# A change to a kernel

A Trainium2 kernel in raw Bass. Each change is traced through the code before it is run; then its result is given, and at the end why.

## The inputs

From the reference program:

~~~python
D_MODEL = 1024
BATCH = 1
SEQ = 512
DEPTH = 1
HEAD_DIM = 64
ATTN_SCALE = HEAD_DIM ** -0.5
SWA_Q_HEADS = 8
SWA_KV_HEADS = 2
SWA_GROUP = SWA_Q_HEADS // SWA_KV_HEADS
SWA_WINDOW = 128
SWA_BLOCK = 128
MOBA_HEADS = 8
MOBA_BLOCK = 256
MOBA_TOPK = 3
MOBA_Q_CHUNK = 32
NUM_BUCKETS = 32
MAX_EXACT = NUM_BUCKETS // 2
MAX_DISTANCE = 2048
N_ATTN_HEADS = SWA_Q_HEADS + MOBA_HEADS
SWA_Q_W = SWA_Q_HEADS * HEAD_DIM
SWA_KV_W = SWA_KV_HEADS * HEAD_DIM
MOBA_W = MOBA_HEADS * HEAD_DIM
N_BRANCHES = 2
IN_WIDTHS = (SWA_Q_W, SWA_KV_W, SWA_KV_W, MOBA_W, MOBA_W, MOBA_W, D_MODEL, D_MODEL)
IN_TOTAL = SWA_Q_W + 2 * SWA_KV_W + 3 * MOBA_W + N_BRANCHES * D_MODEL
D_FF = 4 * D_MODEL
N_MOD = 6
RMS_EPS = 1e-6
DEPTH_2 = 2
N_EVEN = (DEPTH_2 + 1) // 2
N_ODD = DEPTH_2 // 2
MIX_W = D_MODEL
A_WIDTH = MIX_W // 2
A_GROUPS = 8
A_GDIM = A_WIDTH // A_GROUPS
CHUNK = 128
B_WIDTH = MIX_W // 2
B_HEADS = 8
B_HDIM = B_WIDTH // B_HEADS
QBLOCK = 128
C_HEADS = 4
C_V = MIX_W // C_HEADS
def setup_inputs(seed=0):
    out = dict(first_inputs(seed))
    for name, value in second_inputs(seed + 1).items():
        if name != "x":
            out[name + "_2"] = value
    return out
def setup_inputs(seed=0):
    import zlib
    import numpy as np
    out = dict(_drawn_inputs(seed))
    spreads = {}
    factors = {'norm1_g': 7.591,
     'norm2_g': 2.879,
     'attn_sinks': 64.0,
     'sg_ln_g_2': 4.029,
     'sg_ln_b_2': 8.0,
     'sb_q_norm_g_2': 6.675,
     'sb_k_norm_g_2': 6.704,
     'od_conv_b_2': 8.0,
     'od_i_b_2': 64.0,
     'od_out_norm_g_2': 3.662}
    for name, (base, spread) in spreads.items():
        noise = np.random.default_rng([zlib.crc32(name.encode()), seed]).standard_normal(out[name].shape)
        drawn = base * np.exp(spread * noise) if base else spread * noise
        out[name] = jnp.asarray(drawn.astype(out[name].dtype))
    for name, factor in factors.items():
        out[name] = (out[name] * factor).astype(out[name].dtype)
    return out
~~~

## The kernel

This version passes the check below. Parts that the changes do not touch are left out, as marked.

~~~python
import itertools
from contextlib import ExitStack
import numpy as np
import concourse.bass as bass
from concourse import mybir
P = 128
S = 512
KT = 8
F32 = mybir.dt.float32
F32R = mybir.dt.float32r
ALU = mybir.AluOpType
ACT = mybir.ActivationFunctionType
# ... lines 13 to 17 left out
ARENA_N = 16800
COLS = {}
_at = 0
for _name, _n in (("ada_b", 48), ("norm1", 8), ("norm2", 8), ("final", 8), ("mix0", 8), ("mix1", 8),
# ... lines 22 to 31 left out
FIRST = [("qa", n) for n in range(4)] + [("ka", 0), ("va", 0)]
# ... lines 33 to 49 left out
def chunk_plan():
    def columns(*ks):
        return [("ada", k + d) for k in ks for d in (8, 0)]
    plan = columns(0) + FIRST[:2] + columns(1) + FIRST[2:] + columns(2, 3, 4, 5, 6) + [("vb", 0)] + columns(7)
    plan += [("vb", c) for c in (1, 2, 3)]
    late = iter([("ada", j) for j in range(16, 48)])
# ... lines 56 to 62 left out
    def mlp(tag):
        out = []
        for b in range(4):
# ... lines 66 to 74 left out
            elif (tag, b - 1) in FAST:
# ... lines 76 to 91 left out
PLAN = chunk_plan()
PARK = [("ada", k + d) for k in range(1, 7) for d in (8, 0)]
PLACES = (6656, 7680, 8704, 9728, 10752, 11776, 0, 1024, 2560, 3584, 4608, 5632)
def quarter(key):
    return key[1] % 10 if key[0] in ("m0b", "m1b", "m2b") else None
def block_of(key):
    return key[0][:2], key[1] // (10 if key[0][2:] == "b" else 8)
def ring_plan():
    turn, free, fast = {}, {}, False
    at, used, last, tail = 0, [0] * NRAW, [None] * NRAW, 0
    for key in PLAN:
        q = quarter(key)
        if key in PARK or (q is not None and q < 6):
            if q == 5:
                free[key], last[NRAW - 1] = last[NRAW - 1], key
            continue
        if key[0][2:] == "i" and block_of(key) in FAST:
            fast = True
        elif key[0][:2] not in TAGS:
# ... lines 111 to 113 left out
        at = slot + 1
        free[key], last[slot] = last[slot], key
        used[slot] += 1
        turn[key] = (slot, used[slot])
    return turn, free
def split_plan():
    out = []
    for key in PLAN:
        if key[0] == "ada" or quarter(key) is not None:
            continue
        out.append(key)
        tag, blk = key[0][:2], key[1] // 8
        if key[0][2:] == "i" and (tag, blk) in FAST and key[1] % 8 == FF[7]:
# ... lines 127 to 129 left out
SPLITS = split_plan()
NO = {key: n for n, key in enumerate(SPLITS)}
ADAS = [key for key in PLAN if key[0] == "ada"]
# ... lines 133 to 135 left out
ADA_NO = {key: n for n, key in enumerate(ADAS)}
# ... lines 137 to 163 left out
EARLY_KEYS = [("m0i", FF[j]) for j in range(EARLY)]
# ... lines 165 to 214 left out
def build(nc, W, X, CV, PAR, CON, OH, BAND, LNG, LNB, SGB, SGW, RB, OUT):
    scr = nc.dram_tensor("bias_scratch", (16, 640), F32)
    with ExitStack() as ctx:
        def sb(name, shape, dt=F32):
            return ctx.enter_context(nc.sbuf_tensor(name, shape, dt))
        sem = Sems(lambda name: ctx.enter_context(nc.semaphore(name)))
        A, B = [[sb(f"R{b}{p}", [P, KT, S], F32R) for p in "hl"] for b in range(2)]
# ... lines 222 to 225 left out
        XT = sb("XT", [P, KT, S])
# ... lines 227 to 234 left out
        ARENA = sb("ARENA", [P, ARENA_N])
        HX = nc.alloc_sbuf_tensor_at("HX", [P, 6144], F32R, offset=nc.sbuf_base - 4 * ARENA_N)
        Z = [ARENA[:, 6144 + 1024 * n:7168 + 1024 * n] for n in range(4)]
        BP = [ARENA[:, 12288 + 1024 * n:13312 + 1024 * n] for n in range(4)]
        TX = [CSB[:], RAW[:, NRAW - 1, :]]
        PSB = [ctx.enter_context(nc.psum_tensor(f"ps{i}", [P, S], F32)) for i in range(8)]
        def ps(b, lo=0, hi=S):
            return PSB[b][:, lo:hi]
        def pc(name, j=0):
            return par[:, COLS[name][0] + j:COLS[name][0] + j + 1]
# ... lines 245 to 259 left out
        class Arena:
            def __init__(self):
                self.at = 0
            def take(self, *shape):
                n = 1
                for d in shape:
                    n *= d
                v = ARENA[:, self.at:self.at + n]
                self.at += n
                assert self.at <= ARENA_N, self.at
                if len(shape) == 2:
                    v = v.rearrange("p (a b) -> p a b", b=shape[1])
                return v
        ones1, ident = cc("ones")[:, 0:1], cc("ident")
        xs = ARENA[:, 2560:6656].rearrange("p (a b) -> p a b", b=S)
        nrs = NS[:, 7, 0:4]
        ar = Arena()
        QA, KA, QB, KB = ar.take(4, S), ar.take(1, S), ar.take(4, S), ar.take(4, S)
        VA, VB = ar.take(4, 128), ar.take(4, S)
        TR, ER, PT = ar.take(2, S), ar.take(3, 1280), ar.take(2, 1280)
        sm, nsk = ar.take(4, 32), ar.take(8)
        ERS = [ER[:, z, :] for z in range(3)] + [TMP[:].rearrange("p a b -> p (a b)")[:, 0:1280]]
        GB = Arena().take(8, S)
# ... lines 283 to 288 stand in the diff
        VG = ar.take(4, S)
        LG, LB = CSB[:, 0:512], CSB[:, 512:1024]
        SQ2 = CSB[:, 0:512]
        SW, SBT, st = ar.take(8, 128), ar.take(4, 128), ar.take(4, 16)
        ar.at = at0
        stay1, PTE = ar.take(1280), ar.take(2, 1280)
        ar.at = at0 + 3840
        TAKE, stay0, band, HNEG = ar.take(2, 1280), ar.take(1280), ar.take(512), ar.take(32)
        STAY = [stay0, stay1]
        QKE = [(QE if m % 2 == 0 else KE)[:, m // 2, :] for m in range(8)]
        ar = Arena()
        QK, VO, OG, NMB = ar.take(8, S), ar.take(16, 257), ar.take(2, S), ar.take(4, S)
        HTR = [ar.take(4, 256), CSB[:].rearrange("p (a b) -> p a b", b=256)]
        LI, FX = CSB[:, 0:512], CSB[:, 512:1024]
        T2, acol, emc, cs8 = ar.take(S), ar.take(16), ar.take(16), ar.take(2, 32)
        at0 = ar.at
        CT = ar.take(2, 516)
        ar.at = at0
        WR = ar.take(2, 1280)
        SHIFT = CSB[:, 512:512 + 128 * EARLY]
# ... lines 309 to 316 left out
        def mod_col(j):
            return mod[:, j:j + 1]
        def raw(key):
            if key in PARK:
                m = PARK.index(key)
                return ARENA[:, PLACES[m]:PLACES[m] + 1024], f"park{m // 2}", 32
            q = quarter(key)
            if q is not None and q < 6:
                return (BP[q] if q < 4 else TX[q - 4]), f"park{q}", 32 + 16 * (FB[block_of(key)] + 1)
            if key in TURN:
                slot, turn = TURN[key]
                return RAW[:, slot, :], f"raw{slot}", 16 * turn
            tag, blk, p, c = key[0][:2], key[1] // 14, key[1] % 14 // 2, key[1] % 2
            made = 8 * FB[tag, blk]
            name = PRODUCTS[p][1]
            if name in ("B11", "B22", "B21"):
                return raw((tag + "b", 10 * blk + {"B11": 0, "B22": 8, "B21": 6}[name] + c))
            if name == "T2":
                return TX[c], "tadd", made + 3 + c
            if name == "T3":
                return BP[c], "tadd", made + 5 + c
            if name == "T1":
                return BP[2 + c], "tadd", made + 1 + c
            return TX[c], "tadd", made + 7 + c
# ... lines 341 to 358 left out
        def sync(e):
            for i in range(len(PLAN)):
                key = PLAN[i]
                if i == 2:
                    for k in range(0, KT, 2):
                        e.dma_start(XT[:, k:k + 2, :].rearrange("p k s -> p (k s)"),
                                    X[:, S * k:S * k + 2 * S]).then_inc(sem[f"d_x{k}"], 16)
                (tag, blk), q = block_of(key), quarter(key)
                if q is not None and q < 5 and (tag, blk - 1) in FAST:
                    e.wait_ge(sem["w_lo"], split_of(tag, blk - 1, (3, 4, 5)[q // 2], q % 2) + 1)
                elif q == 0 and tag == "m1":
                    e.wait_ge(sem["u_lo"], 4)
                    e.wait_ge(sem["o_lo"], 12)
                elif q == 0 and tag == "m0":
                    e.wait_ge(sem["br_lo"], 8)
                elif q == 4 and tag == "m0":
                    e.wait_ge(sem["shift"], 4)
                elif q == 0:
                    e.wait_ge(sem["ol"], 8)
                before = BEFORE.get(key)
                if before is not None:
                    if before[0] == "ada":
                        e.wait_ge(sem["ada"], ADA_NO[before] + 1)
                    elif quarter(before) == 5:
                        e.wait_ge(sem["w_lo"], split_of(*block_of(before), 5, 1) + 1)
                    elif quarter(before) in (6, 7):
                        e.wait_ge(sem["tadd"], 8 * FB[block_of(before)] + 1 + quarter(before))
                    elif quarter(before) is not None:
# ... lines 387 to 391 left out
                if key == PARK[8]:
                    e.wait_ge(sem["ss"], 1)
                dst, there, _ = raw(key)
                e.dma_start(dst, W[i]).then_inc(sem[there], 16)
# ... lines 396 to 404 left out
        free = {}
        def tensor(e):
            def open_bank(b):
                for name, v in free.pop(b, ()):
                    e.wait_ge(sem[name], v)
# ... lines 410 to 413 left out
            def gemm(jobs, x, ready=None, mid=None, mid_at=5, ks=range(KT)):
                for at, k in enumerate(ks):
                    if at == mid_at and mid is not None:
                        mid()
                    for key, b, after in jobs:
                        n = NO[key]
# ... lines 420 to 426 left out
                        t = three(b, WH[:, s, w], WL[:, s, w], x[0][:, k, :], x[1][:, k, :], at == 0, at == KT - 1)
                        if at == KT - 1:
                            t.then_inc(sem["mm"])
                for key, b, after in jobs:
                    free[b] = (after,)
            def vgemm_part(tag, c0, c, x, banks, after):
# ... lines 433 to 435 left out
                for tt, b in enumerate(banks):
                    if c == 0:
                        open_bank(b)
                    for kk in range(2):
                        k = 2 * c + kk
                        last = k == KT - 1
# ... lines 442 to 448 left out
                        elif last:
# ... lines 450 to 452 left out
            def token_sums(sq, c0, first=True, last=True):
                for tt in range(4):
                    t = e.matmul(PSB[6][:, c0 + tt:c0 + tt + 1], sq[:, 128 * tt:128 * tt + 128], ones1,
# ... lines 456 to 459 left out
                    t = e.transpose(ps(b, 128 * tt, 128 * tt + 128), spread_col(cols[:, tt:tt + 1], P), ident)
                t.then_inc(sem[done])
            def sums(i):
                e.wait_ge(sem["ssq"], SSQ[i + 1])
                open_bank(6)
                token_sums(SQ, 0).then_inc(sem["ss"])
                free[6] = (("rs", RS[i] + 1),)
            def sums_wide(i):
                e.wait_ge(sem["ssq"], SSQ[i + 1])
                open_bank(7)
                e.matmul(ps(7), cc("ones"), SQ[:], start=True, stop=True).then_inc(sem["ss"])
                free[7] = (("sqrt", NORM[i] + 1),)
            def bring(i):
                e.wait_ge(sem["rs"], RS[i] + 2)
                open_bank(7)
                spread(NS[:, i, 0:4], 7, "spr")
                free[7] = (("rb", BRING[i]),)
            def condition():
                e.wait_ge(sem["cs"], 1)
                e.wait_ge(sem["d_c"], 16)
# ... lines 480 to 485 stand in the diff
            def norm_start():
                e.wait_ge(sem["d_con"], 16)
                for at, times in ((2, 2), (3, 2), (4, 2), (5, 2), (6, 1)):
                    e.wait_ge(sem["ssq"], at)
# ... lines 490 to 503 stand in the diff
                    for n in ns:
# ... lines 505 to 510 stand in the diff
                            t.then_inc(sem["mm"])
                            free[n] = (("qkv", n + 1),)
                for ns in ((0, 1), (2,), (3,), (4,), (5,)):
                    part(ns, 0)
                    part(ns, 1)
                for k in range(2, 7):
                    part(range(6), k)
                part((0, 1, 2), 7)
                part((3, 4, 5), 7)
                vgemm_part("vb", 0, 0, A, VBANKS, ("tok", 0))
                e.wait_ge(sem["d_oh"], 48)
                for n, (lo, hi) in enumerate(((0, 512), (512, 640))):
                    open_bank(2 + n)
                    e.matmul(PSB[2 + n][0:16, 0:hi - lo], rbt[0:32, :], oh[0:32, lo:hi],
                             start=True, stop=True).then_inc(sem["vb_ps"])
                    free[2 + n] = (("vb_sb", n + 1),)
                vgemm_part("vb", 0, 1, A, VBANKS, ("tok", 0))
                e.wait_ge(sem["qkv"], 6)
# ... lines 529 to 535 stand in the diff
                kind, c = heads(j)[0], j % 4
                b, c0, w, _ = score_at(j, e_, i)
                q, k = (QA[:, c, :], KA[:, 0, :]) if kind == "s" else (QB[:, c, :], KB[:, c, :])
                k0 = max(0, 128 * (i - 1)) if kind == "s" else 0
                r = slice(64 * e_, 64 * e_ + 64)
                e.matmul(ps(b, c0, c0 + w), q[r, 128 * i:128 * i + 128], k[r, k0:k0 + w],
                         start=True, stop=True).then_inc(sem["qk"])
            def scores(j):
                if j == 0:
                    e.wait_ge(sem["qkv"], 5)
                if j >= 4:
                    e.wait_ge(sem["side"], j + 1)
                if j < 4:
                    for i in range(4):
                        if i % 2 == 0:
                            open_bank(2 + i // 2)
                            open_bank(4 + i // 2)
                        score(j, 0, i)
                        score(j, 1, i)
                else:
                    for b in (2, 4):
# ... lines 557 to 576 left out
                        for jj in range(1 if i == 0 else 2):
                            c0 = SPT[i] - (0 if half == 0 else SPT[2]) + 128 * jj
                            t = e.transpose(ps(b, c0, c0 + 128), E[:, 256 * i + 128 * jj:256 * i + 128 * jj + 128],
                                            ident)
                    t.then_inc(sem["tr"])
                    free[b] = (("ptA", turned(j) + m + 1),)
            def turn_moba(j):
                groups = [(2, ((0, 0),)), (3, ((0, 1), (0, 3))), (4, ((1, 0),)), (5, ((1, 1), (1, 3))),
                          (7, ((0, 2), (1, 2)))]
                for m, (b, parts) in enumerate(groups):
                    open_bank(b)
                    c0 = 0
                    for e_, jb in parts:
                        for i in range(jb, 4):
                            at = MOFF[i] + 128 * jb
                            t = e.transpose(ps(b, c0, c0 + 128), ERS[2 * (j % 2) + e_][:, at:at + 128], ident)
                            c0 += 128
                    t.then_inc(sem["tr"])
                    free[b] = (("ptA", turned(j) + m + 1),)
            def values(j):
# ... lines 597 to 603 stand in the diff
                if kind == "s":
                    for i in range(4):
                        js = [0] if i == 0 else [i - 1, i]
                        for m, jb in enumerate(js):
                            for e_ in range(2):
                                at = SPT[i] + 128 * m
                                t = e.matmul(PSB[6][64 * e_:64 * e_ + 64, 128 * i:128 * i + 128],
                                             VA[:, jb, 64 * e_:64 * e_ + 64], PT[:, e_, at:at + 128],
                                             start=(m == 0), stop=(m == len(js) - 1))
                else:
                    for jb in range(4):
                        for e_, h in enumerate(hs):
                            t = e.matmul(PSB[6][64 * e_:64 * e_ + 64, 128 * jb:512], VB[:, jb, 64 * h:64 * h + 64],
                                         PT[:, e_, MPT[jb]:MPT[jb] + WID[jb]], start=(jb == 0), stop=(jb == 3))
                t.then_inc(sem["pv"])
                free[6] = (("o_lo", j + 1),)
            def gb(n):
                gemm([(("gb", n), n % 2 if n < 2 else WIDE[n % 4], ("gb", n + 1))], A)
            def attention():
                e.wait_ge(sem["d_con2"], 32)
# ... lines 624 to 644 left out
            def merge():
# ... lines 646 to 659 left out
                for n in range(0, 8):
                    if n == 0:
                        gemm([(("wo", j), WIDE[j], ("res_x", RES["wo"] + j + 1)) for j in range(2)], A, lambda k: ("br_lo", k + 1))
                    elif n > 1:
                        gemm([(("wo", n), WIDE[n % 4], ("res_x", RES["wo"] + n + 1))], A)
            def shift_rows():
                e.wait_ge(sem["w_lo"], NO[EARLY_KEYS[-1]] + 1)
                open_bank(0)
                for j in range(EARLY):
                    src = raw(EARLY_KEYS[j])[0]
                    for k in range(KT):
                        g = k % 4
                        t = e.matmul(PSB[0][32 * g:32 * g + 32, 128 * j:128 * j + 128], spread_col(mod_col(24 + k), 32),
                                     src[:, 128 * k:128 * k + 128], start=(k < 4), stop=(k > 3))
                t.then_inc(sem["shift"])
                free[0] = (("shift", 2),)
            def shift_columns():
                e.wait_ge(sem["shift"], 2)
                open_bank(1)
                for j in range(EARLY):
                    t = e.matmul(PSB[1][:, j:j + 1], SHIFT[:, 128 * j:128 * j + 128], ones1, start=True, stop=True)
# ... lines 681 to 689 left out
            def product(tag, blk, p):
# ... lines 691 to 697 left out
                for c in range(2):
# ... lines 699 to 702 left out
                    for tt, b in enumerate(banks):
# ... lines 704 to 717 left out
                        elif c == 1:
                            t.then_inc(sem["pt"])
                for tt, b in enumerate(banks):
                    if not kept:
                        free[b] = (read_done((tag, blk), p, tt),)
                    elif ends:
# ... lines 724 to 746 left out
            def fast_block(tag, blk, x, ready, norm):
                def job(c):
                    return (tag + "i", 8 * blk + FF[c]), in_bank(tag, blk, c), ("mlp_rr", count(tag, 8 * blk + c))
                for c in range(8):
                    if (tag, blk) == ("m0", 0) and c < EARLY:
# ... lines 752 to 754 left out
                        elif c == 1:
                            shift_columns()
                    elif (tag, blk, c) == ("m0", 0, EARLY):
                        gemm([job(c)], x, lambda k: ("h2_lo", k + 1))
                    elif blk == 0 and c == 0:
                        gemm([job(0), job(1)], x, ready, lambda: token_norm(tag, norm), 3)
                    elif blk or c > 1:
# ... lines 762 to 784 left out
            def head_norm(c):
                b = 2 if c else 7
                open_bank(b)
                for m in (2 * c, 2 * c + 1):
                    e.wait_ge(sem["hsq"], m + 1)
                    for tt in range(4):
                        t = e.matmul(PSB[b][:, 8 * m + 2 * tt:8 * m + 2 * tt + 2],
# ... lines 792 to 803 left out
            def spatial():
                e.wait_ge(sem["sw"], 1)
                for gp in range(4):
                    b = WIDE[(2 + gp) % 4]
                    open_bank(b)
                    for tt in range(4):
                        e.wait_ge(sem["ln2"], 4 * tt + 4)
                        for g in (2 * gp, 2 * gp + 1):
                            r0 = 64 * (g % 2)
                            t = e.matmul(PSB[b][r0:r0 + 64, 128 * tt:128 * tt + 128], VG[:, tt, 64 * g:64 * g + 64],
# ... lines 814 to 853 left out
            def st_values(m):
# ... lines 855 to 859 left out
                for jb in range(4):
                    for e_ in range(2):
                        h = 2 * m + e_
                        t = e.matmul(PSB[6][64 * e_:64 * e_ + 64, 128 * jb:512], VE[:, jb, 64 * h:64 * h + 64],
# ... lines 864 to 950 left out
            def gate_columns():
                e.wait_ge(sem["wgs"], 1)
                open_bank(2)
                for k in range(KT):
                    g, c0 = k % 4, COLS["wg"][0] + 32 * k
                    t = e.matmul(PSB[2][32 * g:32 * g + 32, :], par[:, c0:c0 + 32], XT[:, k, :],
# ... lines 957 to 965 left out
            def odd_out():
                def part(j, ks):
                    n, b = NO["owo", j], owo_bank(j)
                    s = n % NHL
                    for k in ks:
# ... lines 971 to 975 left out
                        t = three(b, WH[:, s, w], WL[:, s, w], G[0][:, k, :], G[1][:, k, :], k == 0, k == KT - 1)
                        if k == KT - 1:
# ... lines 978 to 986 left out
            def odd():
# ... lines 988 to 990 left out
                for o in range(2, 8):
# ... lines 992 to 994 left out
                    elif o == 3:
# ... lines 996 to 1002 left out
                for i in range(4):
                    for c0, src in ((0, LI), (16, FX)):
                        t = e.transpose(PSB[6][:, c0 + 4 * i:c0 + 4 * i + 4], src[0:4, 128 * i:128 * i + 128],
# ... lines 1006 to 1035 left out
        def scalar(e):
            his = iter(range(len(SPLITS)))
            def hi(times=1):
                for n in itertools.islice(his, times):
                    src, there, value = raw(SPLITS[n])
# ... lines 1041 to 1043 left out
                    e.activation(slot(n)[0], src, ACT.Copy).then_inc(sem["w_hi"])
# ... lines 1045 to 1055 left out
                e.wait_ge(sem["hsqrt"], 2 * c + 2)
                e.activation(HNEG[:, 8 * c:8 * c + 8], q, ACT.Copy, scale=-1.0).then_inc(sem["hneg"])
            def sqrt_wide(i):
                e.wait_ge(sem["ss"], NORM[i] + 1)
                e.activation(SQ[:], ps(7), ACT.Sqrt, scale=1.0 / 1024, bias=pc("eps")).then_inc(sem["sqrt"])
            def bring(i):
                e.wait_ge(sem["spr"], SPREAD[i])
                e.activation(SQ[:], ps(7), ACT.Copy).then_inc(sem["rb"])
            def square(i, k, x_done):
                e.wait_ge(sem[x_done[0]], x_done[1])
                if k == 0:
                    e.activation(SQ[:], XT[:, 0, :], ACT.Square).then_inc(sem["sq"])
                    return
                if k > 4:
                    e.wait_ge(sem["ssq"], SSQ[i] + k - 4)
                e.activation(TMP[:, k % 4, :], XT[:, k, :], ACT.Square).then_inc(sem["sq"])
            def fold(k, g, x_done, dst=F):
                e.wait_ge(sem[x_done[0]], x_done[1])
                e.activation(dst[0][:, k, :], XT[:, k, :], ACT.Identity, scale=g).then_inc(sem["fhi"])
            def gain(k):
# ... lines 1076 to 1081 stand in the diff
                e.dma_start(con[:, 0:NCON0], CON[:, 0:NCON0]).then_inc(sem["d_con"], 16)
                e.wait_ge(sem["cs"], 2)
# ... lines 1084 to 1098 stand in the diff
                    e.activation(A[0][:, k, :], TMP[:, k % 4, :], ACT.Identity,
                                 bias=mod_col(k)).then_inc(sem["h1_hi"])
                    if k == 1:
                        hi(3)
                    elif k == 5:
                        hi()
            def keep(key, dst, b, done):
                e.wait_ge(sem["mm"], NO[key] + 1)
                e.activation(dst, ps(b), ACT.Copy).then_inc(sem[done])
            def first_projections():
                keep(("qa", 0), QA[:, 0, :], 0, "qkv")
                keep(("qa", 1), QA[:, 1, :], 1, "qkv")
                hi()
                keep(("qa", 2), QA[:, 2, :], 2, "qkv")
                hi()
                keep(("qa", 3), QA[:, 3, :], 3, "qkv")
                keep(("ka", 0), KA[:, 0, :], 4, "qkv")
# ... lines 1116 to 1122 stand in the diff
                    if tt < 3:
                        e.wait_ge(sem["vmm"], tt + 1)
                    else:
                        e.wait_ge(sem["mm"], NO["vb", 3] + 1)
                    e.activation(VB[:, tt, :], ps(VBANKS[tt]), ACT.Copy).then_inc(sem["tok"])
            def softmax(j):
                for m, (e_, i) in enumerate(tiles(j)):
                    z, (_, _, w, off) = 2 * (j % 2) + e_, score_at(j, e_, i)
                    E = ERS[z][:, off:off + w]
                    e.wait_ge(sem["smx"], 8 * j + m + 1)
                    e.activation(E, E, ACT.Exp, bias=sm[:, z, i:i + 1], scale=-1.0,
                                 accum_out=sm[:, z, 8 + i:9 + i]).then_inc(sem["exp"])
            def sinks(j):
                z = 2 * (j % 2)
                e.wait_ge(sem["dn"], 4 * j + 2)
                e.activation(sm[:, z:z + 2, 16:20], sm[:, z:z + 2, 16:20], ACT.Exp).then_inc(sem["skx"])
            def pt_copy(j, m, dst, src):
                e.wait_ge(sem["tr"], turned(j) + m + 1)
                if m == 0:
                    if j:
# ... lines 1143 to 1145 left out
                e.activation(dst, src, ACT.Copy).then_inc(sem["ptA"])
# ... lines 1147 to 1204 left out
            def norm2():
# ... lines 1206 to 1208 left out
                for k in range(KT):
                    e.wait_ge(sem["nrm1"], k + 1)
                    e.activation(F[0][:, k, :], TMP[:, k % 4, :], ACT.Identity,
                                 bias=mod_col(24 + k)).then_inc(sem["h2_hi"])
                    if k in (1, 5):
                        hi()
            def fast_block(tag, blk, norm):
                at, lows = FB[tag, blk], count_lo(tag, 8 * blk) - 1
                for c in range(8):
# ... lines 1218 to 1222 left out
                    if (tag, blk) == ("m0", 0) and c < EARLY:
                        e.wait_ge(sem["scaled"], c + 1)
                        e.wait_ge(sem["shift"], 4)
                        e.activation(x, x, ACT.Relu, bias=NS[:, 1, c:c + 1]).then_inc(sem["mlp_rr"])
# ... lines 1227 to 1271 left out
            def late_fold(tag, at):
                k = LATE[at]
                e.wait_ge(sem["yx"], ADDED[tag] + (9 + at if tag == "m0" else 5 + at // 2))
                e.activation(F[0][:, k, :], XT[:, k, :], ACT.Identity,
                             scale=gs[:, k:k + 1] if tag == "m0" else pc("mix1", k)).then_inc(sem["fhi"])
            def final_square(at):
# ... lines 1278 to 1280 left out
                elif at < 5:
# ... lines 1282 to 1284 left out
                e.activation(TMP[:, at % 4, :] if at else SQ2, XT[:, k, :], ACT.Square,
                             scale=pc("final", k)).then_inc(sem["sqf"])
# ... lines 1287 to 1336 left out
            def st_copies(m):
                def copy(g, dst, src):
# ... lines 1339 to 1341 left out
                    e.activation(dst, src, ACT.Copy).then_inc(sem["sptA"])
# ... lines 1343 to 1353 left out
            def even():
# ... lines 1355 to 1375 left out
                for tt in range(4):
# ... lines 1377 to 1380 left out
                    e.activation(VE[:, tt, :], ps(EBANKS[tt]), ACT.Identity,
# ... lines 1382 to 1409 left out
                for k in range(8):
                    fold(k, pc("mlp0", k), ("res_x", RES["ewo"] + k + 1))
                    square(3, k, ("res_x", RES["ewo"] + k + 1))
                    hi()
            def conv(o):
                n = OQK[o]
                e.wait_ge(sem["c_rr"], o + 1)
                e.activation(TMP[:, o % 4, :], CT[:, o % 2, 3:515], ACT.Identity, scale=pc("convw", 4 * n + 3),
                             bias=pc("convb", n)).then_inc(sem["cv0"])
            def silu(o):
                e.wait_ge(sem["cv"], 3 * o + 3)
                e.activation(QK[:, OQK[o], :], TMP[:, o % 4, :], ACT.Silu).then_inc(sem["silu"])
# ... lines 1422 to 1424 left out
            def v_odd(half):
                for tt in range(4):
# ... lines 1427 to 1431 left out
                    e.activation(VO[:, at:at + 2, 1:257], blocks(ps((0, 1, 4, 5)[tt]), 2), ACT.Identity,
                                 scale=NS[:, 4, tt:tt + 1]).then_inc(sem["tok"])
            def ml_a(h):
# ... lines 1435 to 1438 left out
                for i in range(4):
                    ac = acol[:, 4 * i + h:4 * i + h + 1]
                    e.activation(WR[:, q, OFF[i]:OFF[i] + 128], TMP[:, j, 128 * i:128 * i + 128], ACT.Exp,
                                 bias=ac).then_inc(sem["wx"])
                    if i < 3:
                        e.activation(WR[:, q, OFF[i] + 128:OFF[i] + WID[i]], NMB[:, h, 128 * (i + 1):512], ACT.Exp,
                                     bias=ac).then_inc(sem["wx"])
# ... lines 1446 to 1468 left out
            def odd():
# ... lines 1470 to 1488 left out
                e.activation(T2, T2, ACT.Ln, bias=1.0).then_inc(sem["gx"])
# ... lines 1490 to 1494 left out
                e.activation(emc, PSB[6][:, 16:32], ACT.Exp).then_inc(sem["em"])
# ... lines 1496 to 1510 left out
                        ml_a(h + 1)
                    e.wait_ge(sem["og_rr"], 2 * h + 1)
                    e.activation(OG[:, 0, :], OG[:, 0, :], ACT.Sigmoid).then_inc(sem["og"])
                    og(2 * h + 1)
                    if h == 3:
                        hi()
                    ml_hi(h)
                hi()
                for k in range(8):
                    fold(k, pc("mlp1", k), ("res_x", RES["owo"] + k + 1))
                    square(5, k, ("res_x", RES["owo"] + k + 1))
                    if k:
                        hi()
            start()
            first_projections()
            attention()
            merge()
            norm2()
            mlp("m0", None)
            even()
            mlp("m1", 3)
# ... lines 1532 to 1538 stand in the diff
                    e.wait_ge(sem["w_hi"], n + 1)
                    e.tensor_tensor(wl, src, r32(wh), ALU.subtract).then_inc(sem["w_lo"])
            def ada():
                key = next(adas)
                j, (src, there, value) = key[1], raw(key)
                c0 = COLS["ada_b"][0] + j
                e.wait_ge(sem[there], value)
                e.tensor_tensor_reduce(src, src, CSB[:], 1.0, par[:, c0:c0 + 1], ALU.mult, ALU.add,
                                       mod_col(j)).then_inc(sem["ada"])
            def scale_shift(k):
                if k < 4:
                    ada()
                ada()
            def mean_eps(i, n):
                e.wait_ge(sem["ss"], NORM[i] + 1)
                e.tensor_scalar(n, PSB[6][:, 0:4], 1.0 / 1024, EPS, ALU.mult, ALU.add).then_inc(sem["rs"])
            def rsqrt(i, n):
                e.wait_ge(sem["sqrt"], NORM[i] + 1)
                e.reciprocal(n, n).then_inc(sem["rs"])
            def sums(i):
                mean_eps(i, NS[:, i, 0:4])
# ... lines 1560 to 1565 left out
            def rest(dst, k, src, hi_done, done):
                e.wait_ge(sem[hi_done[0]], hi_done[1])
                e.tensor_tensor(dst[1][:, k, :], src, r32(dst[0][:, k, :]), ALU.subtract).then_inc(sem[done])
# ... lines 1569 to 1573 left out
                e.tensor_tensor(XT[:, k, :], ps(b), XT[:, k, :], ALU.add).then_inc(sem[done])
            def add_gated(k, b, gate, done):
                e.scalar_tensor_tensor(XT[:, k, :], ps(b), gate, XT[:, k, :], ALU.mult, ALU.add).then_inc(sem[done])
            def start():
                def scaled(k):
                    e.wait_ge(sem["g1"], k + 1)
                    e.scalar_tensor_tensor(TMP[:, k % 4, :], XT[:, k, :], gs[:, 8 + k:9 + k], ps(7), ALU.mult,
                                           ALU.mult).then_inc(sem["nrm0"])
                def shifted_rest(k):
                    e.wait_ge(sem["h1_hi"], k + 1)
                    e.scalar_tensor_tensor(A[1][:, k, :], TMP[:, k % 4, :], mod_col(k), r32(A[0][:, k, :]), ALU.add,
                                           ALU.subtract).then_inc(sem["h1_lo"])
                e.wait_ge(sem["cs"], 4)
                e.wait_ge(sem["d_par"], 16)
                scale_shift(0)
                for k in range(1, KT):
                    e.wait_ge(sem["sq"], k + 1)
                    if k > 1:
                        e.wait_ge(sem["ssq"], k - 1)
                    e.tensor_tensor(xs[:, 0, :], xs[:, 0, :], xs[:, k, :], ALU.add).then_inc(sem["ssq"])
# ... lines 1594 to 1606 stand in the diff
                    if k == 2:
                        lo()
                    elif k < 7:
                        ada()
                    shifted_rest(k)
                lo()
                sk = COLS["sinks"][0]
                e.tensor_scalar(nsk, par[:, sk:sk + 8], -1.0, None, ALU.mult).then_inc(sem["nsk"])
            def first_projections():
                lo(2)
                e.wait_ge(sem["d_oh"], 48)
                for n, (c0, c1) in enumerate(((0, 512), (512, 640))):
                    e.wait_ge(sem["vb_ps"], n + 1)
                    e.tensor_tensor(vbias[0:16, c0:c1], PSB[2 + n][0:16, 0:c1 - c0], ohm[0:16, c0:c1],
                                    ALU.add).then_inc(sem["vb_sb"])
                lo(3)
            def softmax(j):
                kind, hs = heads(j)
                for e_ in range(2):
                    e.wait_ge(sem[f"d_T{e_}"], 16 * (j + 1))
# ... lines 1627 to 1641 left out
            def swa_sinks(j):
                for e_, h in enumerate(heads(j)[1]):
                    z = 2 * (j % 2) + e_
                    e.wait_ge(sem["smx"], 8 * j + 8)
                    e.tensor_scalar(sm[:, z, 16:20], sm[:, z, 0:4], pc("sinks", h), None, ALU.add).then_inc(sem["dn"])
# ... lines 1647 to 1669 left out
            def attention():
                for n in range(NP + 1):
# ... lines 1672 to 1675 left out
                    ada()
# ... lines 1677 to 1679 left out
                    ada()
                    lo()
                    if n < NP:
                        ada()
                    if n:
                        close(n - 1, B, n - 1)
                for n in range(6):
                    ada()
                    lo()
                lo()
            def merge():
# ... lines 1691 to 1704 left out
                e.wait_ge(sem["ada"], 48)
# ... lines 1706 to 1708 left out
                for k in range(8):
                    e.wait_ge(sem["mm"], NO["wo", k] + 1)
                    e.wait_ge(sem[f"d_r{k % 4}"], 32)
                    add_gated(k, WIDE[k % 4], mod_col(16 + k), "res_x")
# ... lines 1713 to 1720 left out
            def norm2():
# ... lines 1722 to 1729 left out
                def shifted_rest(k):
                    e.wait_ge(sem["h2_hi"], k + 1)
                    e.scalar_tensor_tensor(F[1][:, k, :], TMP[:, k % 4, :], mod_col(24 + k), r32(F[0][:, k, :]),
                                           ALU.add, ALU.subtract).then_inc(sem["h2_lo"])
                scaled(0)
                for k in range(1, KT):
# ... lines 1736 to 1741 left out
                e.tensor_scalar(NS[:, 1, 0:EARLY], PSB[1][:, 0:EARLY], 1.0 / 32, None, ALU.mult).then_inc(sem["shift"])
                cf, cm = COLS["final"][0], COLS["mix0"][0]
                e.tensor_tensor(gs[:, 0:8], par[:, cf:cf + 8], par[:, cm:cm + 8], ALU.mult)
            def t_add(tag, blk, name, c):
# ... lines 1746 to 1751 left out
                elif name == "T2":
# ... lines 1753 to 1755 left out
                elif name == "T3":
# ... lines 1757 to 1759 left out
                else:
                    e.wait_ge(sem["tadd"], 8 * at + 5 + c)
                    e.wait_ge(sem["w_lo"], split_of(tag, blk, 2, c) + 1)
                    b21 = raw((tag + "b", 10 * blk + 6 + c))[0]
# ... lines 1764 to 1794 left out
            def fast_block(tag, blk, norm):
# ... lines 1796 to 1799 left out
                def h_lo(name, k, m, src):
                    e.wait_ge(sem["mlp_hi"], lows + 4 * k + m)
                    e.tensor_tensor(combo(name, False, k), src, r32(combo(name, True, k)),
                                    ALU.subtract).then_inc(sem["mlp_lo"])
                for c in range(8):
                    i, k, did = 8 * blk + c, c // 2, 16 * at + 4 * (c // 2)
                    if (tag, blk) == ("m0", 0) and c < EARLY:
                        e.wait_ge(sem["h2_lo"], KT)
# ... lines 1808 to 1812 left out
                    if c % 2 == 0:
# ... lines 1814 to 1819 left out
                        elif c == 4:
                            t_add(tag, blk, "T1", 1)
                            t_add(tag, blk, "T2", 0)
                        elif c == 6:
# ... lines 1824 to 1840 left out
                for s in range(1, 14):
# ... lines 1842 to 1854 left out
                    elif s in (5, 7):
                        t_add(tag, blk, "T4", s // 2 - 2)
                    elif s == 4 and (tag, blk + 1) not in FAST:
                        kept_read(tag, blk)
                    elif s % 2 == 0 and s != 4 and (adds or s > 8):
# ... lines 1860 to 1881 left out
                elif adds:
                    y_read(tag, blk, 5)
            def quarter_sum(tag, n):
                row, col = TURNS[n]
                for half, b in enumerate(TURN_BANKS[n]):
                    f = 4 * col + 2 * half
                    e.wait_ge(sem["ytr"], 8 * FTAGS.index(tag) + 2 * n + half + 1)
                    if tag == "m0":
                        for d in range(2):
                            x = XT[:, f + d, 256 * row:256 * row + 256]
                            e.scalar_tensor_tensor(x, ps(b, 256 * d, 256 * d + 256), mod_col(40 + f + d), x, ALU.mult,
# ... lines 1893 to 1896 left out
            def late_rest(tag, at):
                k = LATE[at]
                e.wait_ge(sem["fhi"], FOLD[tag] + at + 1)
                e.scalar_tensor_tensor(F[1][:, k, :], XT[:, k, :], gs[:, k:k + 1] if tag == "m0" else pc("mix1", k),
                                       r32(F[0][:, k, :]), ALU.mult, ALU.subtract).then_inc(sem["flo"])
            def token_mean(tag, norm):
                n = NS[:, 3, 0:4]
                e.wait_ge(sem["tss"], STAGS.index(tag) + 1)
                e.tensor_scalar(n, PSB[6][:, 0:4], 1.0 / 1024, EPS, ALU.mult, ALU.add).then_inc(sem["tms"])
# ... lines 1906 to 1910 left out
            def sums_both():
                na, nb, done = NS[:, 5, 0:4], NS[:, 6, 0:4], sem["rs"]
                e.wait_ge(sem["ss"], 4)
                e.tensor_scalar(na, PSB[6][:, 0:4], 1.0 / 1024, EPS, ALU.mult, ALU.add).then_inc(done)
                e.tensor_scalar(nb, PSB[6][:, 4:8], 1.0 / 1024, None, ALU.mult).then_inc(done)
# ... lines 1916 to 1930 left out
            def head_norm(c):
                for m in (2 * c, 2 * c + 1):
                    mul, add = (1.0, 64 * EPS) if m % 2 == 0 else (1.0 / 64, EPS)
                    e.wait_ge(sem["hss"], 2 * c + 2)
                    e.tensor_scalar(HN[:, 8 * m:8 * m + 8], PSB[2 if c else 7][:, 8 * m:8 * m + 8], mul, add, ALU.mult,
# ... lines 1936 to 1939 left out
            def head_apply(c):
                e.wait_ge(sem["hspr"], c + 1)
                e.wait_ge(sem["gqk"], 1)
                e.scalar_tensor_tensor(QKE[2 * c + 1], QKE[2 * c + 1], pc("qn"), ps(6 if c else 7), ALU.mult,
                                       ALU.mult).then_inc(sem["kn"])
            def scale_x(k):
                e.scalar_tensor_tensor(XT[:, k, :], XT[:, k, :], pc("final", k), ps(6), ALU.mult,
# ... lines 1947 to 1983 left out
            def even():
# ... lines 1985 to 1992 left out
                e.tensor_tensor(pc("qn"), pc("qn"), pc("kn"), ALU.mult).then_inc(sem["gqk"])
# ... lines 1994 to 2020 left out
                for k in range(3, KT):
# ... lines 2022 to 2027 left out
                for m in range(4):
# ... lines 2029 to 2037 left out
                    elif m == 3:
# ... lines 2039 to 2070 left out
                for k in range(8):
                    e.wait_ge(sem["mm"], NO["ewo", k] + 1)
                    add_x(k, ewo_bank(k), "res_x")
                    fold(k, pc("mlp0", k), "ewo")
# ... lines 2075 to 2083 left out
            def taps(o):
                n, t = OQK[o], TMP[:, o % 4, :]
                e.wait_ge(sem["cv0"], o + 1)
                for d in range(3):
                    if d:
                        e.wait_ge(sem["cv"], 3 * o + d)
                    e.scalar_tensor_tensor(t, CT[:, o % 2, d:d + S], pc("convw", 4 * n + d), t, ALU.mult,
# ... lines 2091 to 2166 left out
            def ml_gate(h, e_):
# ... lines 2168 to 2171 left out
                e.scalar_tensor_tensor(TMP[:, e_, :], ps(2 + e_), pc("ong", 2 * h + e_), OG[:, e_, :], ALU.mult,
# ... lines 2173 to 2179 left out
            def odd():
# ... lines 2181 to 2202 left out
                e.tensor_copy(acol, PSB[6][:, 0:16]).then_inc(sem["ac"])
# ... lines 2204 to 2226 left out
                for k in range(8):
# ... lines 2228 to 2231 left out
                    fold(k, pc("mlp1", k), "owo")
# ... lines 2233 to 2245 left out
        def gpsimd(e):
            e.memset(orow, 1.0).then_inc(sem["cs"])
# ... lines 2248 to 2312 left out
def kernel(**inputs):
    import concourse.bacc as bacc
    from concourse.bass_utils import run_bass_kernel_spmd
    v = {k: np.asarray(a) for k, a in inputs.items()}
    def std(w):
        return w.reshape(8, 128, 128).transpose(1, 0, 2).reshape(128, 1024)
    def wide(w, c):
        return w.reshape(8, 128, 512)[2 * c:2 * c + 2].transpose(1, 0, 2).reshape(128, 1024)
    win, ada = v["w_in"][0], v["ada_w"][0]
    wqa = win[:, 0:512].reshape(1024, 2, 4, 64).transpose(0, 2, 1, 3).reshape(1024, 512)
    wba = v["w_branch_a"][0].reshape(2, 4, 64, 1024).transpose(1, 0, 2, 3).reshape(512, 1024)
    wbr = np.concatenate([wba, v["w_branch_b"][0]], axis=0)
    ev, od = v["ev_w_in_2"][0], v["od_w_in_2"][0]
    wg = np.zeros((1024, 32), od.dtype)
    wg[:, 0:8] = od[:, 3072:3080]
    cols = {"qa": wqa, "ka": win[:, 512:640], "va": win[:, 640:768], "qb": win[:, 768:1280],
            "kb": win[:, 1280:1792], "ga": win[:, 2304:3328], "gb": win[:, 3328:4352], "br": wbr,
            "wo": v["w_out"][0], "m0i": v["w_mlp_in"][0], "m1i": v["mlp_w1_2"][0], "m2i": v["mlp_w1_2"][1],
            "eq": ev[:, 1024:1536], "ek": ev[:, 1536:2048], "eu": ev[:, 0:512], "ewo": v["ev_w_out_2"][0],
            "oqk": od[:, 0:1024], "oo": od[:, 2048:3072], "owo": v["od_w_out_2"][0]}
    wides = {"vb": win[:, 1792:2304], "evg": ev[:, 512:1024], "ev": ev[:, 2048:2560]}
    downs = {"m0o": v["w_mlp_out"][0], "m1o": v["mlp_w2_2"][0], "m2o": v["mlp_w2_2"][1]}
    quarters = {t + "b": downs[t + "o"] for t in TAGS}
# ... lines 2336 to 2342 stand in the diff
        elif k in downs:
            blk, m = n // 8, n % 8
            W[i] = std(downs[k][1024 * blk:1024 * blk + 1024, 128 * m:128 * m + 128])
        elif k in quarters:
            blk, half, col, c = n // 10, int(n % 10 > 3), int(n % 10 in (2, 3, 4, 5, 8, 9)), n % 2
            r0 = 1024 * blk + 512 * half + 256 * c
            W[i] = quarters[k][r0:r0 + 256, 512 * col:512 * col + 512].reshape(2, 128, 512).transpose(
                1, 0, 2).reshape(128, 1024)
        elif k == "ov":
            W[i] = wide(od[:, 1024 + 512 * (n // 4):1536 + 512 * (n // 4)], n % 4)
        else:
            W[i] = wide(wides[k], n)
    par = np.zeros((P, NPAR), np.float32)
    def setp(name, a):
        par[:, COLS[name][0]:COLS[name][1]] = a
    def col8(a):
        return a.reshape(-1, 128).T
    setp("ada_b", col8(v["ada_b"]))
    for name, a in (("norm1", v["norm1_g"]), ("norm2", v["norm2_g"]), ("final", v["final_g"]),
                    ("mix0", v["mix_norm_g_2"][0]), ("mix1", v["mix_norm_g_2"][1]),
# ... lines 2363 to 2375 left out
    arrays = {
        "W": W,
# ... lines 2378 to 2393 left out
~~~

## The check

Each version is built for the chip and then run in the instruction-level simulator with its race detector on. The run must end, and the outputs must be finite and agree with the reference within bounds. A version can fail by a data race, a semaphore race, a deadlock, NaN or inf, wrong values, a read of memory that it has not written, or a refusal by the build. The simulator fills memory that was never written with NaN and refuses most reads of bytes that still belong to an earlier tile.

## Change 1, to the kernel above

~~~diff
--- before.py
+++ after.py
@@ -283,6 +283,7 @@
         oh, ohm, vbias = (ARENA[:, 13312 + 640 * n:13952 + 640 * n] for n in range(3))
         rbt = ARENA[:, 15232:15248]
         crow, orow = ARENA[0:1, 15248:16272], ARENA[0:1, 16272:16400]
+        CCOL = ARENA[:, 16400:16408]
         ar = Arena()
         QE, KE, VE, MX, HN = ar.take(4, S), ar.take(4, S), ar.take(4, S), ar.take(4, S), ar.take(64)
         at0 = ar.at
@@ -480,6 +481,15 @@
                 for half in range(2):
                     e.matmul(ps(half), orow, crow[:, 512 * half:512 * half + 512], start=True,
                              stop=True).then_inc(sem["cs"])
+                for k in range(KT):
+                    t = e.matmul(PSB[2][:, k:k + 1], crow[:, 128 * k:128 * k + 128], orow[:, 0:1], start=True, stop=True)
+                t.then_inc(sem["va_tr"])
+            def columns_of_second_tile(j, at):
+                src = raw(("ada", j))[0]
+                for k in range(KT):
+                    t = e.matmul(PSB[3 + at][:, 0:1], src[:, 128 * k:128 * k + 128], CCOL[:, k:k + 1],
+                                 start=k == 0, stop=k == KT - 1)
+                t.then_inc(sem["va_tr"])
             def keep_busy(times):
                 for _ in range(times):
                     e.matmul(PSB[5][:, 0:128], ident, ident, start=True, stop=True)
@@ -490,14 +500,15 @@
                     keep_busy(times)
                 e.wait_ge(sem["ssq"], 7)
                 token_sums(xs[:, 0, :], 0).then_inc(sem["ss"])
+                e.wait_ge(sem["va"], 1)
+                e.wait_ge(sem["park0"], 32)
+                columns_of_second_tile(9, 0)
                 e.wait_ge(sem["rs"], RS[0] + 2)
                 spread(nrs, 7, "spr")
                 free[7] = (("nrm0", 8),)
-                keep_busy(6)
-                e.wait_ge(sem["nrm0"], 1)
-                keep_busy(2)
+                columns_of_second_tile(1, 1)
+                free[4], free[3], free[2] = (("ada", 4),), (("ada", 3),), (("va", 1),)
                 e.wait_ge(sem["h1_hi"], 1)
-                keep_busy(1)
             def first_projections():
                 def part(ns, k):
                     e.wait_ge(sem["h1_lo"], k + 1)
@@ -505,6 +516,7 @@
                         wh, wl = slot(n)
                         if k == 0:
                             e.wait_ge(sem["w_lo"], n + 1)
+                            open_bank(n)
                         w = slice(128 * k, 128 * k + 128)
                         t = three(n, wh[:, w], wl[:, w], A[0][:, k, :], A[1][:, k, :], k == 0, k == KT - 1)
                         if k == KT - 1:
@@ -529,7 +541,7 @@
                 for tt in range(4):
                     t = e.transpose(ps(4, 128 * tt, 128 * tt + 128), TMP[:, 0, 128 * tt:128 * tt + 128], ident)
                 t.then_inc(sem["va_tr"])
-                free[4] = (("va", 1),)
+                free[4] = (("va", 2),)
                 for c in (2, 3):
                     vgemm_part("vb", 0, c, A, VBANKS, ("tok", 0))
             def score(j, e_, i):
@@ -597,7 +609,7 @@
                 kind, hs = heads(j)
                 e.wait_ge(sem["ptA"], turned(j + 1))
                 if j == 0:
-                    e.wait_ge(sem["va"], 1)
+                    e.wait_ge(sem["va"], 2)
                 if j == 4:
                     e.wait_ge(sem["tok"], 4)
                 open_bank(6)
@@ -1076,6 +1088,9 @@
                 g = pc("norm1", k)
                 e.wait_ge(sem["ada"], 2 * k + 1)
                 e.activation(gs[:, 8 + k:9 + k], mod_col(8 + k), ACT.Identity, scale=g, bias=g).then_inc(sem["g1"])
+            def second_tile(j, at):
+                e.wait_ge(sem["va_tr"], 2 + at)
+                e.activation(mod_col(j), PSB[3 + at][:, 0:1], ACT.Identity, bias=pc("ada_b", j)).then_inc(sem["ada"])
             def start():
                 e.dma_start(crow, bass.AP(CV.tensor, CV.offset, [[0, 1], [1, 1024]])).then_inc(sem["d_c"], 16)
                 e.dma_start(par[:, 0:NPAR0], PAR[:, 0:NPAR0]).then_inc(sem["d_par"], 16)
@@ -1084,15 +1099,21 @@
                 e.activation(CSB[:, 0:512], ps(0), ACT.Silu)
                 e.wait_ge(sem["cs"], 3)
                 e.activation(CSB[:, 512:1024], ps(1), ACT.Silu).then_inc(sem["cs"])
+                e.wait_ge(sem["va_tr"], 1)
+                e.activation(CCOL, PSB[2][:, 0:8], ACT.Silu).then_inc(sem["va"])
                 gain(0)
                 for k in range(KT):
                     e.wait_ge(sem[f"d_x{k - k % 2}"], 16)
                     e.activation(xs[:, k, :], XT[:, k, :], ACT.Square).then_inc(sem["sq"])
                 hi(2)
                 sqrt(nrs, RS[0] + 1)
+                second_tile(9, 0)
+                gain(1)
                 hi(1)
-                gain(1)
                 for k in range(KT):
+                    if k == 1:
+                        second_tile(1, 1)
+                        e.wait_ge(sem["ada"], 4)
                     if k > 1:
                         gain(k)
                     e.wait_ge(sem["nrm0"], k + 1)
@@ -1116,7 +1137,7 @@
                 hi()
                 keep(("va", 0), TMP[:, 0, :], 5, "qkv")
                 hi()
-                e.wait_ge(sem["va_tr"], 1)
+                e.wait_ge(sem["va_tr"], 4)
                 e.activation(VA.rearrange("p a b -> p (a b)"), ps(4), ACT.Copy).then_inc(sem["va"])
                 hi()
                 for tt in range(4):
@@ -1532,7 +1553,7 @@
             odd()
             mlp("m2", 5)
         def vector(e):
-            los, adas = iter(range(len(SPLITS))), iter(ADAS)
+            los, adas = iter(range(len(SPLITS))), iter([key for key in ADAS if key[1] not in (1, 9)])
             def lo(times=1):
                 for n in itertools.islice(los, times):
                     src, (wh, wl) = raw(SPLITS[n])[0], slot(n)
@@ -1594,13 +1615,13 @@
                 lo(2)
                 mean_eps(0, nrs)
                 rsqrt(0, nrs)
-                scale_shift(1)
                 e.wait_ge(sem["spr"], 1)
                 scaled(0)
                 scaled(1)
+                lo()
                 shifted_rest(0)
                 shifted_rest(1)
-                lo(3)
+                lo(2)
                 for k in range(2, KT):
                     scale_shift(k)
                     scaled(k)
@@ -2336,7 +2357,9 @@
     plan = chunk_plan()
     W = np.empty((len(plan), 128, 1024), np.float32)
     for i, (k, n) in enumerate(plan):
-        if k == "ada":
+        if k == "ada" and n in (1, 9):
+            W[i] = std(ada[:, 128 * n:128 * n + 128])
+        elif k == "ada":
             W[i] = ada[:, 128 * n:128 * n + 128].T
         elif k in cols:
             W[i] = std(cols[k][:, 128 * n:128 * n + 128])
~~~

### Trace

1. The hunks, in order.
   - `CCOL` is ARENA columns 16400 to 16408.
   - `condition` gains eight K=1 matmuls into bank 2, columns 0 to 7, with one `va_tr` increment. `columns_of_second_tile` adds eight accumulating matmuls into column 0 of bank 3+at, with one `va_tr` increment.
   - `norm_start` gains waits on `va` 1 and `park0` 32 and both column jobs. It sets `free` for banks 2, 3, 4 and drops nine `keep_busy` matmuls and the `nrm0` 1 wait.
   - `part` gains `open_bank(n)`.
   - The bank 4 release and the `values` wait move from `va` 1 to 2.
   - Scalar gains `second_tile`, a Silu into `CCOL` (`va`), and reordered `gain(1)`/`hi(1)`. Its VA copy waits for `va_tr` 4.
   - Vector skips tiles 1 and 9, drops `scale_shift(1)`, and moves one `lo()`.
   - The host stores tiles 1 and 9 with `std`.

2. `CCOL` space. `crow` is 15248:16272 and `orow` 16272:16400, so `CCOL` starts where `orow` ends, inside `ARENA_N = 16800`. In the attention arena, QA, KA, QB and KB end at 6656, VA at 7168, VB at 9216, TR at 10240, ER at 14080, PT at 16640, `sm` at 16768 and `nsk` at 16776. `CCOL` therefore lies under PT, not under `nsk`, which is written early. PT is filled by copies waiting for `tr`, which TensorE raises after its last `CCOL` read, and matmuls complete in program order. No collision.

3. The arithmetic. `crow[:, 128*k:128*k+128]` is the [1,128] stationary operand and `orow[:, 0:1]` a [1,1] one, so bank 2 column k holds c[128k+p] on partition p. Silu gives `CCOL`. `std` places w[128k+p, m] at partition p, column 128k+m. The product sums over p, then over k, into output partition m. That equals the dot product the vector path formed from the transposed tile. The `ada_b` column enters as the Identity bias, where vector used it as the reduction's start. Values agree.

4. PSUM bits. Each bank 2 matmul has `start=True`. The Trainium skill's PSUM page states that such a matmul clears the bank's bits and not its data, so seven earlier columns survive. In banks 3 and 4 only k=0 starts, and no other matmul enters the bank before k=7. The accumulation is sound.

5. Does scalar read bank 2 safely? It waits `va_tr` 1, attached to the eighth matmul. TensorE next touches banks 5 and 6, then waits `va` 1. The first projection matmul in bank 2 also calls `open_bank(2)`. Bank 3 is read after `va_tr` 2 while TensorE works in banks 7 and 4; bank 4 after `va_tr` 3. `open_bank(3)` waits `ada` 3 and `open_bank(4)` waits `ada` 4, both raised by the reading activations. Ordered.

6. Are the inputs there? `PARK` starts (ada 9), (ada 1), places 6656 and 7680, both on `park0`; 32 is the full count of the two DMAs. Each is sent before (qa 2) in the plan, and the shown `ss` wait comes only later, at `PARK[8]`. VA at 6656 later overwrites tile 9, after `va_tr` 4. VB from 7168 waits `vmm` or `mm`; those increments all come from TensorE after its reads. `ada_b` needs `d_par`: vector waits for it before its first `ada`, and scalar's `gain(0)` waits `ada` 1 before `second_tile`. `orow` is covered by `cs` 1 and `crow` by `d_c`.

7. Can `ada`, now raised by two engines, be met by different increments? Vector gives 1 and 2 in `scale_shift(0)`, before its `ssq` adds. TensorE waits `ssq` 7 before the tile 9 job, so scalar's increment on `va_tr` 2 is number 3. Tile 1 is number 4 by scalar order, and scalar waits `ada` 4 before the k=1 activation. Vector's next `ada()` is in `scale_shift(2)`, after `shifted_rest(1)`, which waits `h1_hi` 2. That increment follows scalar's wait for 4, so number 5 cannot overtake. `gain(2)` waits 5, tile 10 as before.

8. The count. Vector in `start`: 2, then 2+2+1+1+1+1 = 8 from `scale_shift`, then 4 from k=3..6, that is 14; with scalar's 2 it is 16, the old total of 16. The skipped-key iterator has 46 entries, leaving 32 for later. `wait_ge(sem["ada"], 48)` still gets 48.

9. Readers of the two columns. `gain(1)` waits `ada` 3 after `second_tile(9)`, closing the same-engine read. The k=1 bias read waits `ada` 4. Vector's `shifted_rest(1)` reads `mod_col(1)` after `h1_hi` 2. All three are gated.

10. Could the new waits close a cycle? Scalar: CCOL needs only `condition`; squares; `hi(2)`; `sqrt` needs vector's `rs`, which needs `ss`, raised before the new TensorE waits. `second_tile(9)` needs `va_tr` 2, given before TensorE waits `rs`. TensorE then gets `rs` from vector's reciprocal, spreads, and runs tile 1 without asking for `nrm0`. Scalar at k=0 needs `nrm0` 1, which needs `spr` and `g1` 1; `scaled(1)` needs `g1` 2, already issued. Vector's early `lo()` needs `w_hi` 3 from `hi(1)`, placed before the k loop; its `lo(2)` needs 5, and `hi(3)` after k=1 reaches 6. No cycle. The body of `hi` is partly left out, but `hi(1)` now stands behind `second_tile(9, 0)` and `gain(1)`, and `hi(3)` behind `second_tile(1, 1)` and the wait for `ada` 4.

11. Renumbered `va` and `va_tr`. TensorE raises 1, 2, 3, and 4 with the VA transposes. Scalar raises `va` to 1 with CCOL and 2 with VA. Bank 4's release and `values` use 2, the VA copy 4. Other users in left-out lines cannot be checked.

12. The removed `nrm0` 1 wait guarded only bank 5 filler matmuls; bank 7 keeps `("nrm0", 8)`.

13. Weighing: the riskiest new access is the second engine incrementing `ada`. It is closed by scalar's `e.wait_ge(sem["ada"], 4)` before the k=1 activation, with vector's `h1_hi` 2 wait behind it. Nothing printed breaks; the forecast is a pass.

Verdict before the run: it passes the check (chance of passing: 87 in 100).

### Result

The version passed the check.

## Why change 1 passed

A near version failed with a data race:

~~~text
PsumBankConflict: PSUM bank conflict (core 0): PE WRITE(ps3) and the earlier Activation READ(ps3) both use PSUM bank 3, partitions 0-31, and nothing orders them: the earlier instruction is Activation instruction #19 and engine PE is only synchronized with Activation instructions through #18.
Prior Instruction I-836 : ACT Activation wait:S[va_tr]>=2 out=[dt.float32@mod_set+9:[[48, 128], [1, 1]]] in=[dt.float32@ps3_set:[[512, 128], [1, 1]], dt.float32@par_set+9:[[421, 128], [1, 1]], 1, 0] func=ActivationFunctionType.Identity  update:S[ada]++1
[cut]
~~~

From that version to this one:

~~~diff
--- before.py
+++ after.py
@@ -488,5 +488,5 @@
                 src = raw(("ada", j))[0]
                 for k in range(KT):
-                    t = e.matmul(PSB[3][:, at:at + 1], src[:, 128 * k:128 * k + 128], CCOL[:, k:k + 1],
+                    t = e.matmul(PSB[3 + at][:, 0:1], src[:, 128 * k:128 * k + 128], CCOL[:, k:k + 1],
                                  start=k == 0, stop=k == KT - 1)
                 t.then_inc(sem["va_tr"])
@@ -508,5 +508,5 @@
                 free[7] = (("nrm0", 8),)
                 columns_of_second_tile(1, 1)
-                free[3] = (("ada", 4),)
+                free[4], free[3], free[2] = (("ada", 4),), (("ada", 3),), (("va", 1),)
                 e.wait_ge(sem["h1_hi"], 1)
             def first_projections():
@@ -1091,5 +1091,5 @@
             def second_tile(j, at):
                 e.wait_ge(sem["va_tr"], 2 + at)
-                e.activation(mod_col(j), PSB[3][:, at:at + 1], ACT.Identity, bias=pc("ada_b", j)).then_inc(sem["ada"])
+                e.activation(mod_col(j), PSB[3 + at][:, 0:1], ACT.Identity, bias=pc("ada_b", j)).then_inc(sem["ada"])
             def start():
                 e.dma_start(crow, bass.AP(CV.tensor, CV.offset, [[0, 1], [1, 1024]])).then_inc(sem["d_c"], 16)
@@ -1114,4 +1114,5 @@
                     if k == 1:
                         second_tile(1, 1)
+                        e.wait_ge(sem["ada"], 4)
                     if k > 1:
                         gain(k)
~~~

The place most easily broken is PSUM bank 3. `second_tile(9, 0)` reads the tile 9 sum on the scalar engine after `va_tr` 2, while TensorE goes on to `columns_of_second_tile(1, 1)`. Before that job TensorE waits only `rs` at `RS[0] + 2`, whose chain passes through scalar's `sqrt`. `second_tile(9, 0)` is queued after the `sqrt`, so nothing has ordered its read. The line that keeps this right is `PSB[3 + at][:, 0:1]`, in the matmul and in the reader: tile 1 goes to bank 4.

The near version put both tiles in `PSB[3][:, at:at + 1]`. Its message names the read as I-836, writing `mod_set+9` from `ps3_set` with `va_tr` >= 2, which is `second_tile(9, 0)`. It puts that at Activation #19, with PE synchronized only through #18. The PE writer is cut off; likely it is a matmul of `columns_of_second_tile(1, 1)`. Column 1 against column 0 did not help. The deciding rule is the Trainium skill's PSUM rule, and the message agrees: engines are kept apart by bank and 32-partition quadrant, not by address.

Later writers are held by `free[4], free[3], free[2] = (("ada", 4),), (("ada", 3),), (("va", 1),)` with `open_bank(n)`.

On a chip. No chip run of this version is shown, and a pass in the simulator leaves that open.

The trace in hindsight. The forecast was right. Step 5 decided it: "Bank 3 is read after `va_tr` 2 while TensorE works in banks 7 and 4", which is the separation the near version lacked. Step 13 instead ranked the second engine's `ada` increments as the riskiest access. The recount holds: vector raises 2 + 8 + 4 = 14, scalar 2, and 46 - 14 = 32 tiles remain for the wait on 48. The pass settles step 11's doubt about unseen users of `va` and `va_tr`, and step 10's about the left-out part of `hi`, as far as the simulator goes.

To carry over. When a change has one engine read a matmul result while TensorE starts the next small result, check that the two use different PSUM banks or that a wait on the read lies between; different columns of one bank do not separate them.
